# A change to a kernel

A Trainium2 kernel in raw Bass. Each change is traced through the code before it is run; then its result is given, and at the end why.

## The inputs

From the reference program:

~~~python
D_MODEL = 2048
BATCH = 1
SEQ = 256
DEPTH = 1
D_MIX = D_MODEL
D_RWKV = D_MIX // 2
RWKV_HEAD = 64
RWKV_HEADS = D_RWKV // RWKV_HEAD
D_POOL = D_MIX - D_RWKV
POOL_WINDOWS = (2, 4, 8, 16)
N_POOL_GROUPS = len(POOL_WINDOWS)
POOL_GROUP = D_POOL // N_POOL_GROUPS
DECAY_LORA = max(32, int(round(1.8 * D_RWKV ** 0.5 / 32)) * 32)
AAA_LORA = max(32, int(round(1.8 * D_RWKV ** 0.5 / 32)) * 32)
GATE_LORA = max(32, int(round(0.6 * D_RWKV ** 0.8 / 32)) * 32)
RWKV_SPLITS = (D_RWKV, 2 * D_RWKV, 3 * D_RWKV, 3 * D_RWKV + DECAY_LORA, 3 * D_RWKV + DECAY_LORA + AAA_LORA)
N_RWKV_COLS = 3 * D_RWKV + DECAY_LORA + AAA_LORA + GATE_LORA
D_IN = N_RWKV_COLS + D_POOL
D_FF = ((8 * D_MODEL // 3 + 255) // 256) * 256
CONV_WIDTH = 3
N_MOD = 6
RMS_EPS = 1e-6
GN_EPS = 64e-5
L2_EPS = 1e-12
D_CONV = D_MODEL // 2
N_HEADS = 16
N_KV_HEADS = 4
HEAD_DIM = 64
D_ATTN = N_HEADS * HEAD_DIM
D_KV = N_KV_HEADS * HEAD_DIM
WINDOW = 128
BLOCK = 128
ROPE_THETA = 10000.0
EPS = 1e-6
def setup_inputs(seed=0):
    out = dict(first_inputs(seed))
    for name, value in second_inputs(seed + 1).items():
        if name != "x":
            out[name + "_2"] = value
    return out
def setup_inputs(seed=0):
    import zlib
    import numpy as np
    out = dict(_drawn_inputs(seed))
    spreads = {}
    factors = {'a0': 3.887,
     'ln_x_w': 3.633,
     'ln_x_b': 8.0,
     'pool_b': 8.0,
     'conv_b': 7.147,
     'norm_mix_g_2': 2.962,
     'b_gate_2': 8.0,
     'sink_logits_2': 64.0,
     'norm_ffn_g_2': 14.03,
     'ffn_conv_b_2': 13.757,
     'norm_final_g_2': 7.875}
    for name, (base, spread) in spreads.items():
        noise = np.random.default_rng([zlib.crc32(name.encode()), seed]).standard_normal(out[name].shape)
        drawn = base * np.exp(spread * noise) if base else spread * noise
        out[name] = jnp.asarray(drawn.astype(out[name].dtype))
    for name, factor in factors.items():
        out[name] = (out[name] * factor).astype(out[name].dtype)
    return out
~~~

## The kernel

This version passes the check below. Parts that the changes do not touch are left out, as marked.

~~~python
from contextlib import ExitStack
import concourse.bass as bass
from concourse import mybir
ALU = mybir.AluOpType
ACT = mybir.ActivationFunctionType
AX = mybir.AxisListType
F32 = mybir.dt.float32
F32R = mybir.dt.float32r
P = 128
T = 256
DM = 2048
KT = DM // P
# ... lines 13 to 28 left out
RMS_EPS = 1e-6
# ... lines 30 to 39 left out
FIRST_CHUNK = {}
# ... lines 41 to 63 left out
RAW = [6 * KT + c for c in range(N_WEIGHT_CHUNKS)]
# ... lines 65 to 111 left out
    return HALF_STEPS.index(n) if n in HALF_STEPS else None
# ... lines 113 to 122 left out
WOUT_ORDER = (0, 1, 2, 3, 8, 9, 10, 11, 12, 13, 14, 15, 4, 5, 6, 7)
def blocks_program(nc, stream, x_in, param_in, lora_in, pool_w_in, pool_inv_in, res_in, wkv_in, att_in, out):
    with ExitStack() as ctx:
        def sb(name, shape, dt=F32):
            return ctx.enter_context(nc.sbuf_tensor(name, shape, dt))
        def sem(name):
            return ctx.enter_context(nc.semaphore(name))
# ... lines 130 to 138 left out
        gs = sb("gs", [P, 2, KT])
# ... lines 140 to 144 left out
        ssq = sb("ssq", [P, T])
        rstd = sb("rstd", [P, T])
        wssq = sb("wssq", [P, T])
        yb = sb("yb", [P, 4, T])
        ft = sb("ft", [P, 2, T])
        joined = sb("joined", [P, 2, T])
        small = sb("small", [P, 32])
# ... lines 152 to 170 left out
        mix = rec("mix", [P, KT, T])
# ... lines 172 to 194 left out
        kk, bv, t1 = yb[:, 0:2], yb[:, 2:4], ft[:, :]
# ... lines 196 to 204 left out
        gates = att("gates", [P, 2 * KT, T])
        ya2 = att("ya2", [P, NR, 2, T], F32R)
        oa2 = att("oa2", [P, NR, 2, T], F32R)
        yahi, yalo = ya2[:, :, 0], ya2[:, :, 1]
        oahi, oalo = oa2[:, :, 0], oa2[:, :, 1]
        qr = att("qr", [P, T])
        vtok = att("vtok", [P, 2, 2 * P])
# ... lines 212 to 217 stand in the diff
        rms_eps = res[:, 384:385]
        gn_eps = res[:, 385:386]
        prodmask = cw[:, 0:256]
        eye = cw[:, 640:704]
        scanmask = cw[:, 704:960]
        cos, sin = catt[:, 0:256], catt[:, 256:512]
        rot, band = catt[:, 512:640], catt[:, 640:1152]
        bank = [ctx.enter_context(nc.psum_tensor(f"bank{n}", [P, 512], F32)) for n in range(8)]
        aux, ada = bank[2], bank[3]
        work = bank[4:8]
        raw_full = [sem(f"raw_full{n}") for n in range(RING)]
        x_loaded, par_loaded, res_loaded = sem("x_loaded"), sem("par_loaded"), sem("res_loaded")
        lora_loaded, wkv_loaded = sem("lora_loaded"), sem("wkv_loaded")
        pool_loaded, att_loaded = sem("pool_loaded"), sem("att_loaded")
        out_stored = sem("out_stored")
        hi_ready, lo_ready, half_used, tile_sum = sem("hi_ready"), sem("lo_ready"), sem("half_used"), sem("tile_sum")
        token_shifted, tapped, opened, gate_ready = sem("token_shifted"), sem("tapped"), sem("opened"), sem("gate_ready")
        ada_used, ada_copied, ada_turned, mod_ready = sem("ada_used"), sem("ada_copied"), sem("ada_turned"), sem("mod_ready")
        crep_ready, derived = sem("crep_ready"), sem("derived")
        sq_ready, ssq_ready, stat_ready, std_ready = sem("sq_ready"), sem("ssq_ready"), sem("stat_ready"), sem("std_ready")
        normed, ahi_ready, a_ready = sem("normed"), sem("ahi_ready"), sem("a_ready")
        xnew = sem("xnew")
# ... lines 240 to 246 stand in the diff
        bonus_in, bonus_sum, bonus_added, prep_done = sem("bonus_in"), sem("bonus_sum"), sem("bonus_added"), sem("prep_done")
        products, products_masked, turned, tok_ready = sem("products"), sem("products_masked"), sem("turned"), sem("tok_ready")
        level_ready, level_z, level_zs, level_t, level_done = (
            sem("level_ready"), sem("level_z"), sem("level_zs"), sem("level_t"), sem("level_done"))
        state_zero, r_mm, r_ready, u_mm, u_ready = sem("state_zero"), sem("r_mm"), sem("r_ready"), sem("u_mm"), sem("u_ready")
        s_mm, s_ready, y_mm, y_ready = sem("s_mm"), sem("s_ready"), sem("y_mm"), sem("y_ready")
        mean_sum, centred, var_in, var_sum, gn_std, gn_out, mixed = (
            sem("mean_sum"), sem("centred"), sem("var_in"), sem("var_sum"), sem("gn_std"), sem("gn_out"), sem("mixed"))
        pool_z, pool_mm, pool_out = sem("pool_z"), sem("pool_mm"), sem("pool_out")
        rot_mm, roped, vt_mm, vt_ready = sem("rot_mm"), sem("roped"), sem("vt_mm"), sem("vt_ready")
        score_mm, masked, shifted, expd, divided = sem("score_mm"), sem("masked"), sem("shifted"), sem("expd"), sem("divided")
        av_mm, av_ready = sem("av_mm"), sem("av_ready")
        kk_half, kk_raw, normed_y, convolved = sem("kk_half"), sem("kk_raw"), sem("normed_y"), sem("convolved")
        yahi_ready, ya_ready, merged = sem("yahi_ready"), sem("ya_ready"), sem("merged")
        pt_mm, pt_ready, o_mm, oahi_ready, oa_ready = sem("pt_mm"), sem("pt_ready"), sem("o_mm"), sem("oahi_ready"), sem("oa_ready")
# ... lines 262 to 274 left out
        def pcol(name, n, count=1):
            return par[:, bass.ds(PCOL[name] + n, count)] if not isinstance(n, int) else par[:, PCOL[name] + n:PCOL[name] + n + count]
        def one(t, n):
            if isinstance(n, int):
                return t[:, n]
            return t[:, bass.ds(n, 1)].rearrange("p o n -> p (o n)")
        def col(t, n):
            return t[:, n:n + 1] if isinstance(n, int) else t[:, bass.ds(n, 1)]
        def flat(t):
            return t.rearrange("p a b -> p (a b)")
        def kept(t, n):
            return t[:, n:n + 2] if isinstance(n, int) else t[:, bass.ds(n, 2)]
        FILLS = ["h1", "mixed", "h2", "u1", "gmix", "u2"]
        SUMS = ["x0", "x1", "x2", "x4", "x5"]
        READ_BEFORE = {"h1": 0, "mixed": 2 * (FIRST_CHUNK["wout"]), "h2": 2 * FIRST_CHUNK["up1"],
                       "u1": 2 * FIRST_CHUNK["qkv"], "gmix": 2 * FIRST_CHUNK["ao"], "u2": 2 * FIRST_CHUNK["up2"]}
        def make_chain(eng, counter):
            now = {"n": 0, "i": 0, "per": 0, "due": 0}
            def link(ins):
                now["n"] += 1
                ins.then_inc(counter, 1)
                eng.wait_ge(counter, now["n"] + now["per"] * now["i"])
# ... lines 297 to 300 left out
            def leave(start, times):
                per = now["per"]
                now["n"] += per * start
                assert now["n"] == now["due"], f"{now['n'] - now['due']} links more in the loop's body than said"
                now["n"] += per * (times - 1)
                now["i"], now["per"] = 0, 0
# ... lines 307 to 309 left out
        def _(sp):
            sp.dma_start(par[:], param_in).then_inc(par_loaded, 16)
            sp.dma_start(res[:], res_in).then_inc(res_loaded, 16)
            def load(r):
                static, i, per = r
                four = static - PLACE[FIRST_CHUNK["wout"]]
                if 0 <= four < 4:
                    first, kt = RAW[FIRST_CHUNK["wout"]], WOUT_ORDER[4 * four]
                    src = stream[first:first + 4, :, kt * P:(kt + 4) * P].rearrange("j p n -> p j n")
                    dst = raw[:, static % RING].rearrange("p (j k) n -> p j (k n)", j=4)
                    sp.dma_start(dst, src).then_inc(raw_full[static % RING], 16)
                    return
                dst = raw[:, static % RING].rearrange("p k n -> p (k n)")
                if isinstance(i, int):
# ... lines 324 to 326 left out
                sp.dma_start(dst, src).then_inc(raw_full[static % RING], 16)
            for r in range(2):
                load((r, 0, 0))
            sp.dma_start(x[:], x_in).then_inc(x_loaded, 16)
            for r in range(2, RING):
                load((r, 0, 0))
            with sp.Fori(1, ADA0 // RING) as i:
                for q in range(RING):
                    sp.wait_ge(ada_used, RING * i + (q - 3))
                    load((q, i, RING))
            def freed(r):
                what, n = ORDER[r]
                if what == "w":
                    sp.wait_ge(lo_ready, 2 * n + 2)
                else:
                    sp.wait_ge(ada_used, (0 if what == "first" else ADA0) + n + 1)
            looped = max(LAST_ADA + RING, PLACE[FIRST_CHUNK["wout"] + 3]) + 1
            for r in range(ADA0, looped):
                freed(r - RING)
                load((r, 0, 0))
                if r == ADA0 + RING - 1:
                    sp.dma_start(lora_w[:], lora_in).then_inc(lora_loaded, 16)
                    sp.dma_start(cw[:], wkv_in).then_inc(wkv_loaded, 16)
            c0 = ORDER[looped - RING][1]
            count = (N_RAW - looped) // RING
            with sp.Fori(0, count) as i:
                for q in range(RING):
                    sp.wait_ge(lo_ready, 2 * (c0 + q) + 2 + 2 * RING * i)
                    load((looped + q, i, RING))
# ... lines 356 to 362 stand in the diff
                pe.wait_ge(lo_ready, k + 1 + dh * i)
                mm = blocks_product(k, t, blocks, pair, starts, stops, ready)
                mm.then_inc(half_used, 1)
            def blocks_product(k, t, blocks, pair, starts, stops, ready=None):
                for n, (b, kt) in enumerate(blocks):
                    if ready is not None:
                        pe.wait_ge(a_ready, ready + kt + 1)
                    wh, wl = whi[:, k % RING, b], wlo[:, k % RING, b]
                    last = n == len(blocks) - 1
                    nc.tensor.matmul(tile_bank(t), wh, flat(pair[:, kt]), start=starts and n == 0, stop=False)
                    mm = nc.tensor.matmul(small_half(t), wl, pair[:, kt, 0], start=False, stop=stops and last)
# ... lines 374 to 377 left out
            def full_half(phase, n, i, per_iter, fill=None):
# ... lines 379 to 382 left out
                ready = 16 * FILLS.index(fill) if fill is not None and n < 2 else None
                product(k, i, 2 * per_iter, t, [(b, 8 * (n % 2) + b) for b in range(8)], act2,
                        n % 2 == 0, n % 2 == 1, ready)
            def first_four(phase, order, fill):
                f = FILLS.index(fill)
                for half in range(8):
                    k = 2 * FIRST_CHUNK[phase] + half
                    pe.wait_ge(lo_ready, k + 1)
                    for n in range(4 * (half // 2), 4 * (half // 2) + 4):
                        if half % 2 == 0:
                            pe.wait_ge(a_ready, 16 * f + n + 1)
                        for j in range(2):
                            mm = blocks_product(k, FIRST_TILE[phase] + 2 * (half % 2) + j, [(4 * j + n % 4, order[n])], act2,
                                                n == 0, n == KT - 1)
                    mm.then_inc(half_used, 1)
            def ada_chunk(r, n):
                kt = n % KT
                pe.wait_ge(raw_full[r % RING], 16 * (r // RING + 1))
                if kt == 0 and n // KT:
                    pe.wait_ge(ada_copied, n // KT)
                src = raw[:, r % RING].rearrange("p k n -> p (k n)")
                for g in range(4):
                    mm = nc.tensor.matmul(ada[32 * g:32 * g + 32, :], crep[:, kt], src[:, 512 * g:512 * g + 512],
                                          start=kt == 0, stop=kt == KT - 1, tile_position=(0, 32 * g))
                mm.then_inc(ada_used, 1)
            def ada_turn(n):
                pe.wait_ge(ada_copied, n + 1)
                for b in range(4):
# ... lines 411 to 421 stand in the diff
                for kt in range(KT):
                    ada_chunk(KT * v + kt, KT * v + kt)
                if v == 0:
                    ada_turn(0)
                else:
                    pe.wait_ge(mod_ready, 1)
# ... lines 428 to 450 left out
            def hold(signal, value):
                pe.wait_ge(signal, value)
                pe.sem_inc(pe_held, 1)
# ... lines 454 to 588 left out
            def recurrence_step(n, g):
# ... lines 590 to 597 left out
                for part, steps in ((0, first), (1, then)):
                    if n in steps:
                        step, more = steps[n]
# ... lines 601 to 709 left out
            def attend(n, i, kv):
                j = 4 * kv + i
                if n == 0:
                    pe.wait_ge(roped, j + 2)
                    nc.tensor.matmul(work[0][:, 0:T], rot, one(qkv, 4 * kv + i), start=True, stop=True).then_inc(rot_mm, 1)
# ... lines 715 to 742 left out
            for kv in range(2):
# ... lines 744 to 749 left out
                with pe.Fori(1 - kv, 4) as i:
# ... lines 751 to 753 left out
            with pe.Fori(0, 4) as i:
# ... lines 755 to 764 left out
            stat("x5")
        SCALED = {"lora": 0, "wkv": 3, "up1": 3 + 6 * NGROUP, "up2": 3 + 6 * NGROUP + 2 * NF}
        @block.scalar
        def _(act):
            def cut_hi(k, i=0, dh=0, dr=0):
                if isinstance(i, int) and k + dh * i >= 2 * N_WEIGHT_CHUNKS:
# ... lines 771 to 775 left out
                nc.scalar.activation(whi[:, k % RING], raw[:, r % RING, 8 * (k % 2):8 * (k % 2) + 8], ACT.Copy)\
# ... lines 777 to 781 left out
            def std(name):
                act.wait_ge(stat_ready, SUMS.index(name) + 1)
                nc.scalar.activation(rstd[:], aux[:, 0:T], ACT.Sqrt, bias=rms_eps, scale=1.0 / DM).then_inc(std_ready, 1)
            def fill_hi(fill, shift):
                f = FILLS.index(fill)
                if READ_BEFORE[fill]:
                    act.wait_ge(half_used, READ_BEFORE[fill])
                with act.Fori(0, 4) as i:
                    for q in range(4):
                        act.wait_ge(normed, 16 * (f if f == 0 else f - 1 if f < 4 else f - 2) + q + 1 + 4 * i)
                        if shift is None:
                            nc.scalar.activation(one(ahi, 4 * i + q), yb[:, q], ACT.Copy).then_inc(ahi_ready, 1)
                        else:
                            nc.scalar.activation(one(ahi, 4 * i + q), yb[:, q], ACT.Identity, bias=col(mod[:, shift], 4 * i + q))\
# ... lines 796 to 806 stand in the diff
            act.wait_ge(x_loaded, 16)
            act.wait_ge(res_loaded, 16)
            square("x0", 0, 0, 0, x[:, 0])
            square("x0", 1, 0, 0, x[:, 1])
            with act.Fori(1, 8) as i:
                for q in range(2):
                    square("x0", q, i, 2, one(x, 2 * i + q))
            def copy_ada(n):
                act.wait_ge(ada_used, KT * (n + 1))
                if n:
                    act.wait_ge(ada_turned, n)
                nc.scalar.activation(ada_row[:], ada[:, :], ACT.Copy).then_inc(ada_copied, 1)
# ... lines 819 to 824 left out
            for n in range(2 * LORA_CHUNKS):
                lead("lora", n, 0, 0)
                if n % 2 == 1:
                    j = n // 2
                    act.wait_ge(tile_sum, j + 1)
                    nc.scalar.activation(lora_x[:, j], joined[:, j % 2], ACT.Identity, scale=om_mu[:, j:j + 1]).then_inc(scaled, 1)
# ... lines 831 to 835 left out
            def lora_decay(j):
                act.wait_ge(lora_mm, j + 1)
                for w, (dst, bias) in enumerate(((mix, "w0"), (aa, "a0"))):
                    for p in range(2):
                        nc.scalar.activation(dst[:, 2 * j + p], work[2 * (j % 2) + w][:, p * T:(p + 1) * T], ACT.Sigmoid,
                                             bias=pcol(bias, 2 * j + p)).then_inc(lora_out, 1)
            def shifted_tile(s, m):
# ... lines 843 to 852 left out
                nc.scalar.activation(dst, joined[:, t % 2], ACT.Identity, scale=col(om_mu, 3 + 8 * (m // 2) + m % 2 + 2 * s))\
# ... lines 854 to 859 left out
            def keys_out(g):
                act.wait_ge(av_mm, g + 1)
                nc.scalar.activation(av[:].rearrange("p a h t -> p (a h t)"), work[3][:, :], ACT.Copy).then_inc(av_ready, 1)
# ... lines 863 to 865 left out
            def group_std(g):
                act.wait_ge(var_sum, g + 1)
                nc.scalar.activation(flat(zmat[:]), aux[:, :], ACT.Sqrt, bias=gn_eps, scale=1.0 / HEAD).then_inc(gn_std, 1)
# ... lines 869 to 873 left out
            def decay_out(i):
                act.wait_ge(cumulated, i + 1)
                nc.scalar.activation(flat(ep[:]), flat(en[:]), ACT.Exp, scale=-EXP_HALF).then_inc(decays, 1)
                nc.scalar.activation(flat(ea[:]), flat(ea[:]), ACT.Exp, scale=-EXP_HALF).then_inc(decays, 1)
                act.wait_ge(decays, 2 + 3 * i)
                nc.scalar.activation(flat(en[:]), flat(en[:]), ACT.Exp, scale=EXP_HALF).then_inc(decays, 1)
# ... lines 880 to 882 left out
            def key_norm(i):
                act.wait_ge(kk_sum, i + 1)
                nc.scalar.activation(flat(t2[:]), aux[:, :], ACT.Sqrt).then_inc(kk_norm, 1)
# ... lines 886 to 892 left out
            def pool_outputs(j):
                act.wait_ge(pool_mm, j + 1)
                for d in range(2):
                    nc.scalar.activation(mix[:, NR + 2 * j + d], work[j % 3][:, d * T:(d + 1) * T], ACT.Identity,
                                         scale=pcol("pool_scale", 2 * j + d), bias=pbs[:, 2 * j + d:2 * j + d + 1])\
                        .then_inc(pool_out, 1)
            def mixed_high(first, count):
                nc.scalar.activation(ahi[:, first:first + count], mix[:, first:first + count], ACT.Copy).then_inc(ahi_ready, count)
# ... lines 901 to 947 left out
            def residual(phase, name, four_first=False):
# ... lines 949 to 953 left out
                with act.Fori(1 if four_first else 0, 4) as i:
                    for n in range(8):
                        lead(phase, n, i, 4)
                        if n % 2 == 1:
                            residual_square(phase, name, n // 2, i)
            def residual_square(phase, name, j, i):
# ... lines 960 to 971 stand in the diff
                    nc.scalar.activation(yb[:, j], joined[:, j % 2], ACT.Identity, scale=pcol(conv, 3 * j + tap + 12 * i),
                                         bias=pcol(bias, j + 4 * i)).then_inc(scaled, 1)
                def silu(p, i):
                    act.wait_ge(tapped, 2 * which * NF + 2 * p + 2 + 4 * i)
                    nc.scalar.activation(yb[:, 2 * p + 1], yb[:, 2 * p + 1], ACT.Silu).then_inc(silu_ready, 1)
                def high(p, i):
                    act.wait_ge(gated, which * NF + p + 1 + 2 * i)
                    nc.scalar.activation(one(ffhi, p + 2 * i), ft[:, p], ACT.Copy).then_inc(ffhi_ready, 1)
# ... lines 980 to 995 left out
                with act.Fori(1, 22) as i:
# ... lines 997 to 1000 left out
            def down(phase, name):
# ... lines 1002 to 1006 left out
                with act.Fori(0, 3) as i:
                    body(i)
                body(3)
            residual("wout", "x1", True)
            std("x1")
            fill_hi("h2", 3)
# ... lines 1013 to 1021 stand in the diff
            with act.Fori(0, 2) as i:
                for n in range(24):
                    lead("cvb", n, i, 12)
                    if n % 6 == 5:
                        act.wait_ge(opened, n // 6 + 1 + 4 * i)
                        nc.scalar.activation(one(yahi, n // 6 + 4 * i), ft[:, (n // 6) % 2], ACT.Copy).then_inc(yahi_ready, 1)
            act.wait_ge(vt_mm, 1)
            nc.scalar.activation(flat(vtok[:]), work[1][:, :], ACT.Copy).then_inc(vt_ready, 1)
            def attend(n, i, kv):
                j = 4 * kv + i
                if n == 2:
                    act.wait_ge(shifted, 2 * j + 1)
                    for e in range(2):
                        for b in range(2):
                            nc.scalar.activation(prob[:, e, b], prob[:, e, b], ACT.Exp, bias=small[:, 4 + 2 * e + b:5 + 2 * e + b],
                                                 accum_out=small[:, 12 + 2 * e + b:13 + 2 * e + b]).then_inc(expd, 1)
                    act.wait_ge(shifted, 2 * j + 2)
                    nc.scalar.activation(small[:, 8:12], small[:, 8:12], ACT.Exp).then_inc(expd, 1)
                if n == 4:
                    for e in range(2):
                        act.wait_ge(pt_mm, 2 * j + e + 1)
                        if e == 0:
                            if not isinstance(j, int) or j:
                                act.wait_ge(o_mm, j)
                        nc.scalar.activation(flat(pt[:, 2 * e:2 * e + 2]), work[1 + e][:, :], ACT.Copy).then_inc(pt_ready, 1)
                if n == 6:
                    act.wait_ge(o_mm, j + 1)
                    nc.scalar.activation(one(oahi, j), work[3][:, 0:T], ACT.Copy).then_inc(oahi_ready, 1)
            for kv in range(2):
                def body(i, kv=kv):
                    for n in range(8):
                        cut_hi(2 * FIRST_CHUNK["gates"] + 32 * kv + n + 3, i, 8, 4)
                        if n % 2 == 1:
                            j = 16 * kv + n // 2
                            act.wait_ge(tile_sum, FIRST_TILE["gates"] + j + 1 + 4 * i)
                            nc.scalar.activation(one(gates, j + 4 * i), one(gates, j + 4 * i), ACT.Sigmoid,
                                                 bias=pcol("b_gate", j + 4 * i)).then_inc(gate_ready, 1)
# ... lines 1059 to 1061 left out
                with act.Fori(1 - kv, 4) as i:
                    body(i)
            act.wait_ge(half_used, READ_BEFORE["gmix"])
            with act.Fori(0, 4) as i:
                for n in range(8):
                    lead("ao", n, i, 4)
                    if n % 2 == 1:
                        act.wait_ge(merged, n // 2 + 1 + 4 * i)
                        nc.scalar.activation(one(ahi, n // 2 + 4 * i), ft[:, (n // 2) % 2], ACT.Copy).then_inc(ahi_ready, 1)
            residual("mix", "x4")
            std("x4")
            fill_hi("u2", None)
# ... lines 1074 to 1079 stand in the diff
            def cut_lo(k, i=0, dh=0, dr=0):
                if isinstance(i, int) and k + dh * i >= 2 * N_WEIGHT_CHUNKS:
                    return
                r = PLACE[k // 2] if k // 2 < N_WEIGHT_CHUNKS else N_RAW + k // 2 - N_WEIGHT_CHUNKS
                dve.wait_ge(hi_ready, k + 1 + dh * i)
                nc.vector.tensor_tensor(wlo[:, k % RING], raw[:, r % RING, 8 * (k % 2):8 * (k % 2) + 8],
# ... lines 1086 to 1090 left out
            def join(dst, phase, j, i=0, per=0):
                dve.wait_ge(half_used, 2 * FIRST_CHUNK[phase] + (j + 1) * HALVES[phase] + HALVES[phase] * per * i)
                halves = tile_bank(FIRST_TILE[phase] + j).rearrange("p (h t) -> p t h", h=2)
                nc.vector.tensor_reduce(dst, halves, AX.X, ALU.add).then_inc(tile_sum, 1)
            def reciprocal_std(name):
                dve.wait_ge(std_ready, SUMS.index(name) + 1)
                link(nc.vector.reciprocal(rstd[:], rstd[:]))
            def fill_lo(fill, scale, shift, rstd=rstd):
                f = FILLS.index(fill)
                u = f if f == 0 else f - 1 if f < 4 else f - 2
                def normed_tile(q, i):
                    if not (isinstance(i, int) and i == 0):
                        dve.wait_ge(a_ready, 16 * f + q + 1 + 4 * i - 4)
                    nc.vector.scalar_tensor_tensor(out=yb[:, q], in0=one(x, q + 4 * i), scalar=scale(q + 4 * i), in1=rstd[:],
                                                   op0=ALU.mult, op1=ALU.mult).then_inc(normed, 1)
                def low_tile(q, i):
                    dve.wait_ge(normed, 16 * u + q + 1 + 4 * i)
                    dve.wait_ge(ahi_ready, 16 * f + q + 1 + 4 * i)
                    nc.vector.scalar_tensor_tensor(out=one(alo, q + 4 * i), in0=yb[:, q],
                                                   scalar=0.0 if shift is None else col(mod[:, shift], q + 4 * i),
                                                   in1=one(ahi, q + 4 * i).bitcast(F32), op0=ALU.add, op1=ALU.subtract)\
                        .then_inc(a_ready, 1)
                def four(i):
                    normed_tile(0, i)
                    normed_tile(1, i)
                    for q in range(4):
                        if q < 2:
                            normed_tile(q + 2, i)
                        low_tile(q, i)
                four(0)
                with dve.Fori(1, 4) as i:
                    four(i)
            dve.wait_ge(par_loaded, 16)
            nc.vector.tensor_scalar(om_mu[:], pcol("mu", 0, 27), -1.0, 1.0, ALU.mult, ALU.add).then_inc(derived, 1)
            nc.vector.tensor_scalar(om_ka[:], pcol("k_a", 0, NR), -1.0, 1.0, ALU.mult, ALU.add).then_inc(derived, 1)
            nc.vector.tensor_tensor(pbs[:], pcol("pool_b", 0, NR), pcol("pool_scale", 0, NR), ALU.mult).then_inc(derived, 1)
            dve.wait_ge(derived, 3)
            def mod_columns(n):
# ... lines 1129 to 1131 left out
                bias = pcol("b_ada", KT * n, KT).rearrange("p (g b) -> p g b", g=4)
                nc.vector.tensor_tensor(dst, src, bias, ALU.add).then_inc(mod_ready, 1)
# ... lines 1134 to 1144 left out
            def token_shift(dst, t, mu):
                nc.vector.scalar_tensor_tensor(out=dst[:, 1:T], in0=joined[:, t % 2, 0:T - 1], scalar=mu, in1=dst[:, 1:T],
                                               op0=ALU.mult, op1=ALU.add).then_inc(token_shifted, 1)
# ... lines 1148 to 1153 left out
            def preparation(n, i):
# ... lines 1155 to 1163 left out
                if n == 4 + 2 * late:
                    dve.wait_ge(token_shifted, LORA_CHUNKS + 2 + 6 * i)
                    nc.vector.tensor_scalar(kk[:, 0], kraw[:, 0], pcol("k_k", 2 * i), None, ALU.mult).then_inc(kk_half, 1)
                    dve.wait_ge(kk_half, i + 1)
                    nc.vector.tensor_scalar(kk[:, 1], kraw[:, 1], pcol("k_k", 2 * i + 1), None, ALU.mult).then_inc(kk_raw, 1)
# ... lines 1169 to 1198 left out
            def bonus_value(i):
                dve.wait_ge(bonus_sum, i + 1)
                dve.wait_ge(token_shifted, LORA_CHUNKS + 6 + 6 * i)
                nc.vector.tensor_tensor(bv, aux[:, :].rearrange("p (a t) -> p a t", a=2), vraw[:], ALU.mult).then_inc(bonus_added, 1)
            def masked_products(g):
                for b in range(4):
                    dve.wait_ge(products, 4 * g + b + 1)
                    nc.vector.tensor_tensor(nb[:, 2 * b:2 * b + 2].rearrange("p m w t -> p m (w t)"),
                                            work[b][:, :].rearrange("p (m x) -> p m x", m=2),
                                            prodmask.unsqueeze(1).to_broadcast([P, 2, 256]), ALU.mult).then_inc(products_masked, 1)
# ... lines 1209 to 1211 left out
            def level_start(g):
# ... lines 1213 to 1215 left out
                nc.vector.tensor_tensor(tinvt[:], mats(work[3]), eyes, ALU.add).then_inc(level_done, 1)
# ... lines 1217 to 1219 left out
            def level_add(g, level):
                dve.wait_ge(level_t, 9 * g + 2 * level - 1)
                if level < 5:
                    nc.vector.tensor_tensor(tinvt[:], tinvt[:], mats(work[2]), ALU.add).then_inc(level_done, 1)
                    dve.wait_ge(level_t, 9 * g + 2 * level)
                    link(nc.vector.tensor_tensor(tinv[:], tinv[:], mats(work[1]), ALU.add))
                else:
                    nc.vector.tensor_tensor(tinv[:], tinv[:], mats(work[1]), ALU.add).then_inc(level_done, 1)
            def r_out(g, c):
# ... lines 1229 to 1232 left out
                nc.vector.tensor_tensor(rs[e:e + 64], work[0][e:e + 64, 0:256].rearrange("p (h t) -> p h t", h=4),
                                        av[e:e + 64, c // 2], ALU.add).then_inc(r_ready, 1)
# ... lines 1235 to 1247 left out
            def centre(g):
                dve.wait_ge(mean_sum, g + 1)
                nc.vector.scalar_tensor_tensor(out=flat(t2[:]), in0=aux[:, :], scalar=-1.0 / HEAD, in1=flat(t2[:]), op0=ALU.mult,
                                               op1=ALU.add).then_inc(centred, 1)
# ... lines 1252 to 1337 left out
            def mixed_low(first, count, at):
                dve.wait_ge(ahi_ready, 16 * FILLS.index("mixed") + at + count)
# ... lines 1340 to 1350 left out
            def residual_tile(phase, j, i, scale):
                t = FIRST_TILE[phase] + j
                dst = one(x, j + 4 * i)
                def add(half):
                    if scale is None:
                        return nc.vector.tensor_tensor(dst, half, dst, ALU.add)
                    return nc.vector.scalar_tensor_tensor(out=dst, in0=half, scalar=col(mod[:, scale], j + 4 * i), in1=dst,
                                                          op0=ALU.mult, op1=ALU.add)
                link(add(small_half(t)))
                add(large_half(t)).then_inc(tile_sum, 1)
# ... lines 1361 to 1375 left out
            def up(phase, conv, taps, which):
                def gate(p, i):
                    dve.wait_ge(silu_ready, which * NF + p + 1 + 2 * i)
                    nc.vector.tensor_tensor(ft[:, p], yb[:, 2 * p + 1], yb[:, 2 * p], ALU.mult).then_inc(gated, 1)
                def low(p, i):
                    dve.wait_ge(ffhi_ready, which * NF + p + 1 + 2 * i)
                    nc.vector.tensor_tensor(one(fflo, p + 2 * i), ft[:, p], one(ffhi, p + 2 * i).bitcast(F32),
                                            ALU.subtract).then_inc(ff_ready, 1)
                def taps_of(j, i):
                    dve.wait_ge(scaled, SCALED[phase] + j + 1 + 4 * i)
                    for m, (tap, back) in enumerate(taps):
                        dst, src = (slice(back, T), slice(0, T - back)) if back > 0 else (slice(0, T + back), slice(-back, T))
                        ins = nc.vector.scalar_tensor_tensor(out=yb[:, j, dst], in0=joined[:, j % 2, src],
                                                             scalar=pcol(conv, 3 * j + tap + 12 * i), in1=yb[:, j, dst],
                                                             op0=ALU.mult, op1=ALU.add)
# ... lines 1391 to 1393 left out
                def body(i, first=False):
                    for n in range(8):
                        lead(phase, n, i, 4)
                        if n % 2 == 1:
                            join(joined[:, n // 2 % 2], phase, n // 2, i, 4)
# ... lines 1399 to 1411 left out
                with dve.Fori(1, 22) as i:
                    enter(i, 1, 4)
                    body(i)
                    leave(1, 21)
# ... lines 1416 to 1418 left out
            def down(phase, scale):
                def body(i):
                    for j in range(4):
                        for n in range(6 * j, 6 * j + 6):
                            lead(phase, n, i, 12)
                        done(phase, 6 * j + 5, i, 12)
                        residual_tile(phase, j, i, scale)
                with dve.Fori(0, 3) as i:
                    enter(i, 0, 4)
# ... lines 1428 to 1452 stand in the diff
                enter(i, 0, 12)
                for n in range(24):
                    lead("cvb", n, i, 12)
                    j = n // 6
                    t = FIRST_TILE["cvb"] + n // 2
                    if n % 2 == 1:
                        join(yb[:, 0] if n % 6 == 1 else yb[:, 3], "cvb", n // 2, i, 12)
                        dve.wait_ge(tile_sum, t + 1 + 12 * i)
                    if n % 6 == 3:
                        link(nc.vector.tensor_tensor(yb[:, 1], yb[:, 3], yb[:, 0], ALU.mult))
                        cvj = 3 * j + 12 * i
                        link(nc.vector.tensor_scalar(yb[:, 2], yb[:, 1], pcol("conv_a_w", cvj + 1), None, ALU.mult))
                        link(nc.vector.scalar_tensor_tensor(out=yb[:, 2, 1:T], in0=yb[:, 1, 0:T - 1], scalar=pcol("conv_a_w", cvj),
                                                            in1=yb[:, 2, 1:T], op0=ALU.mult, op1=ALU.add))
                        nc.vector.scalar_tensor_tensor(out=yb[:, 2, 0:T - 1], in0=yb[:, 1, 1:T], scalar=pcol("conv_a_w", cvj + 2),
                                                       in1=yb[:, 2, 0:T - 1], op0=ALU.mult, op1=ALU.add).then_inc(convolved, 1)
                    if n % 6 == 5:
                        dve.wait_ge(convolved, j + 1 + 4 * i)
                        nc.vector.tensor_tensor(ft[:, j % 2], yb[:, 3], yb[:, 2], ALU.mult).then_inc(opened, 1)
                        dve.wait_ge(yahi_ready, j + 1 + 4 * i)
                        nc.vector.tensor_tensor(one(yalo, j + 4 * i), ft[:, j % 2], one(yahi, j + 4 * i).bitcast(F32), ALU.subtract)\
                            .then_inc(ya_ready, 1)
                leave(0, 2)
            def rope(dst, src, turned_bank):
                link(nc.vector.tensor_tensor(turned_rot, turned_bank, sin, ALU.mult))
                link(nc.vector.tensor_tensor(dst, src, cos, ALU.mult))
                nc.vector.tensor_tensor(dst, dst, turned_rot, ALU.add).then_inc(roped, 1)
            turned_rot = ft[:, 0]
# ... lines 1481 to 1487 left out
            def attend(n, i, kv):
                j = 4 * kv + i
                if n == 0:
                    dve.wait_ge(rot_mm, j + 2)
                    if not isinstance(j, int) or j:
                        dve.wait_ge(score_mm, 2 * j)
                    dve.wait_ge(roped, j + 2)
                    rope(qr[:], one(qkv, 4 * kv + i), work[0][:, 0:T])
                if n == 1:
                    for e in range(2):
                        dve.wait_ge(score_mm, 2 * j + e + 1)
                        if e == 0 and (not isinstance(j, int) or j):
                            dve.wait_ge(pt_mm, 2 * j)
                        nc.vector.scalar_tensor_tensor(out=flat(prob[:, e]), in0=work[1 + e][:, :], scalar=HEAD ** -0.5, in1=band,
                                                       op0=ALU.mult, op1=ALU.add).then_inc(masked, 1)
# ... lines 1503 to 1507 left out
                    nc.vector.tensor_scalar(small[:, 4:8], small[:, 0:4], -1.0, None, ALU.mult).then_inc(shifted, 1)
                    nc.vector.tensor_tensor(small[:, 8:12].rearrange("p (e b) -> p e b", e=2), sink, m, ALU.subtract).then_inc(shifted, 1)
                if n == 3:
                    dve.wait_ge(expd, 5 * j + 5)
                    link(nc.vector.tensor_tensor(small[:, 12:16], small[:, 12:16], small[:, 8:12], ALU.add))
                    link(nc.vector.reciprocal(small[:, 12:16], small[:, 12:16]))
                    for m in range(4):
                        ins = nc.vector.tensor_scalar(prob[:, m // 2, m % 2], prob[:, m // 2, m % 2], small[:, 12 + m:13 + m], None,
# ... lines 1516 to 1519 left out
                if n == 6:
                    dve.wait_ge(oahi_ready, j + 1)
                    nc.vector.tensor_tensor(one(oalo, j), work[3][:, 0:T], one(oahi, j).bitcast(F32), ALU.subtract).then_inc(oa_ready, 1)
            for kv in range(2):
                def body(i, kv=kv):
                    for n in range(8):
                        cut_lo(2 * FIRST_CHUNK["gates"] + 32 * kv + n + 2, i, 8, 4)
                        if n % 2 == 1:
                            j = 16 * kv + n // 2
                            join(one(gates, j + 4 * i), "gates", j, i, 4)
# ... lines 1530 to 1532 left out
                with dve.Fori(1 - kv, 4) as i:
                    enter(i, 1 - kv, 9)
                    body(i)
                    leave(1 - kv, 3 + kv)
            dve.wait_ge(gate_ready, 2 * KT)
            with dve.Fori(0, 4) as i:
                enter(i, 0, 8)
                for n in range(8):
                    lead("ao", n, i, 4)
                    t = FIRST_TILE["ao"] + n
                    ct = n // 2 + 4 * i
                    part = (n // 2) % 2
                    join(yb[:, 2 * part + n % 2], "ao", n, i, 8)
                    dve.wait_ge(tile_sum, t + 1 + 8 * i)
                    link(nc.vector.tensor_tensor(yb[:, 2 * part + n % 2], yb[:, 2 * part + n % 2], one(gates, ct + KT * (n % 2)),
                                                 ALU.mult))
                    if n % 2 == 1:
                        nc.vector.tensor_tensor(ft[:, part], yb[:, 2 * part], yb[:, 2 * part + 1], ALU.add).then_inc(merged, 1)
                        dve.wait_ge(ahi_ready, 16 * FILLS.index("gmix") + n // 2 + 1 + 4 * i)
                        nc.vector.tensor_tensor(one(alo, ct), ft[:, part], one(ahi, ct).bitcast(F32), ALU.subtract).then_inc(a_ready, 1)
                leave(0, 4)
            residual("mix", None)
            reciprocal_std("x4")
            fill_lo("u2", lambda n: pcol("norm_ffn_g", n), None)
# ... lines 1557 to 1563 stand in the diff
            def sum_squares(name):
                s = SUMS.index(name)
                if s:
                    pool.wait_ge(stat_ready, s)
# ... lines 1568 to 1582 stand in the diff
                    pool.wait_ge(y_mm, 4 * g)
                    pool.sem_inc(pool_held, 1)
                nc.gpsimd.memset(state[:, 0], 0.0).then_inc(state_zero, 1)
                pool.wait_ge(products_masked, 4 * g + 4)
                for level in range(6):
                    if level >= 2:
                        pool.wait_ge(level_z, 6 * g + level - 1)
                        pool.wait_ge(level_done, 6 * g + level - 1)
                    mask = cw[:, 256 + CH * level:256 + CH * (level + 1)].unsqueeze(1).to_broadcast([P, 8, CH])
                    nc.gpsimd.tensor_tensor(bm[:, level % 2], nb[:, :, 0], mask, ALU.mult).then_inc(level_ready, 1)
            levels(0)
            with pool.Fori(1, NGROUP) as i:
# ... lines 1595 to 1598 left out
            for j in range(NPOOL):
# ... lines 1600 to 1604 left out
                for level in range(j + 1):
                    step = 1 << level
                    link(nc.gpsimd.tensor_tensor(dst[:, :, 16:16 + T], src[:, :, 16:16 + T], src[:, :, 16 - step:16 + T - step], ALU.add))
                    src, dst = dst, src
                link(nc.gpsimd.tensor_tensor(dst[:, :, 16:16 + T], src[:, :, 16:16 + T],
                                             pool_inv[:, j].unsqueeze(1).to_broadcast([P, 2, T]), ALU.mult))
                nc.gpsimd.tensor_tensor(u, dst[:, :, 16:16 + T], u, ALU.subtract).then_inc(pool_z, 1)
# ... lines 1612 to 1619 stand in the diff
    import numpy as np
    return np.ascontiguousarray(v.reshape(-1, 128).T)
def _chunks(w):
    k, n = w.shape
    return w.reshape(k // 128, 128, n // 128, 128).transpose(2, 1, 0, 3).reshape(n // 128, 128, k)
def _down_chunks(w):
# ... lines 1626 to 1638 left out
def _constants():
# ... lines 1640 to 1642 left out
    res = np.concatenate([np.eye(128), np.ones((128, 128)), p // 64 == j // 64, np.full((128, 1), RMS_EPS),
# ... lines 1644 to 1661 left out
def kernel(**inputs):
# ... lines 1663 to 1673 left out
    ada = a["w_ada"][0].reshape(KT, 128, 6, DM).transpose(2, 0, 1, 3).reshape(6 * KT, 128, DM)
# ... lines 1675 to 1740 left out
~~~

## The check

Each version is built for the chip and then run in the instruction-level simulator with its race detector on. The run must end, and the outputs must be finite and agree with the reference within bounds. A version can fail by a data race, a semaphore race, a deadlock, NaN or inf, wrong values, a read of memory that it has not written, or a refusal by the build. The simulator fills memory that was never written with NaN and refuses most reads of bytes that still belong to an earlier tile. The race detector takes semaphore waits and drains, with what follows from them, as order. Queue order serves between TensorE's matmuls and transposes, except in the row-tile case below; on another engine it does not order a compute instruction's write after an earlier compute instruction's read, whatever the distance. It also counts as data races, when nothing orders them, two engines on one PSUM bank and 32-partition quadrant, reads included; two matmuls from different row tiles of one tiling mode into one bank and quadrant; and two Pool instructions in which different Q7 cores both read or both write the same 16 partitions, the cores being counted from each operand's start partition. A wait on an engine's compute instruction covers its earlier compute instructions. Most reads of SBUF or PSUM bytes last written under another tensor's name are refused, padding included.

## Change 1, to the kernel above

~~~diff
--- before.py
+++ after.py
@@ -212,6 +212,8 @@
         prob = att("prob", [P, 2, 2, T])
         catt = att("catt", [P, N_CATT])
         pt = yb
+        eps_sum = joined[:, 0, 0:P]
+        eps_twice = small[:, 24:25]
         ident = res[:, 0:128]
         ones = res[:, 128:256]
         headones = res[:, 256:384]
@@ -240,7 +242,7 @@
         scaled, gated, silu_ready = sem("scaled"), sem("gated"), sem("silu_ready")
         ffhi_ready, ff_ready = sem("ffhi_ready"), sem("ff_ready")
         dve_chain, pool_chain = sem("dve_chain"), sem("pool_chain")
-        second_mean, second_std = sem("second_mean"), sem("second_std")
+        twice_ready, twice_std, constants, weighed = sem("twice_ready"), sem("twice_std"), sem("constants"), sem("weighed")
         pe_held, pool_held = sem("pe_held"), sem("pool_held")
         lora_act, lora_mm, lora_out = sem("lora_act"), sem("lora_mm"), sem("lora_out")
         cumulated, decays, kk_sq, kk_sum, kk_norm = sem("cumulated"), sem("decays"), sem("kk_sq"), sem("kk_sum"), sem("kk_norm")
@@ -356,7 +358,10 @@
             for q in range((N_RAW - looped) % RING):
                 sp.wait_ge(lo_ready, 2 * (c0 + q) + 2 + 2 * RING * count)
                 load((looped + q + RING * count, 0, 0))
-            sp.wait_ge(out_stored, 16)
+            for q in range(0, 4, 2):
+                sp.wait_ge(xnew, KT + q + 1)
+                sp.dma_start(out[:, 4 * q:4 * q + 4], x[:, 4 * q:4 * q + 4]).then_inc(out_stored, 16)
+            sp.wait_ge(out_stored, 16 * 4)
         @block.tensor
         def _(pe):
             def product(k, i, dh, t, blocks, pair, starts, stops, ready=None):
@@ -411,11 +416,18 @@
                     mm = nc.tensor.transpose(aux[:, b * P:(b + 1) * P], ada_row[:, b * P:(b + 1) * P], ident)
                 mm.then_inc(ada_turned, 1)
             def stat(name):
-                pe.wait_ge(ssq_ready, 17 * (SUMS.index(name) + 1))
-                mm = nc.tensor.matmul(aux[:, 0:T], ones, ssq[:], start=True, stop=True)
+                n = SUMS.index(name)
+                pe.wait_ge(ssq_ready, 16 * (n + 1))
                 if name == "x2":
-                    mm = nc.tensor.matmul(aux[:, T:2 * T], ones, wssq[:], start=True, stop=True)
-                mm.then_inc(stat_ready, 1)
+                    pe.wait_ge(constants, 1)
+                    nc.tensor.matmul(ada[:, 0:T], ones, wssq[:], start=True, stop=False)
+                    nc.tensor.matmul(ada[:, 0:T], eps_sum, ssq[:], start=False, stop=False)
+                    pe.wait_ge(sq_ready, 16 * (n + 1))
+                    nc.tensor.matmul(ada[:, 0:T], ones, yb[:, 1], start=False, stop=False)
+                    nc.tensor.matmul(ada[:, 0:T], eps_sum, ft[:, 1], start=False, stop=True).then_inc(twice_ready, 1)
+                nc.tensor.matmul(aux[:, 0:T], ones, ssq[:], start=True, stop=False)
+                pe.wait_ge(sq_ready, 16 * (n + 1))
+                nc.tensor.matmul(aux[:, 0:T], ones, ft[:, 1], start=False, stop=True).then_inc(stat_ready, 1)
             pe.wait_ge(res_loaded, 16)
             pe.wait_ge(crep_ready, 1)
             for v in range(2):
@@ -796,11 +808,8 @@
                                 .then_inc(ahi_ready, 1)
             def square(name, ct, i, step, source):
                 s = SUMS.index(name)
-                if isinstance(i, int) and ct + step * i < 2:
-                    if s:
-                        act.wait_ge(ssq_ready, 17 * s)
-                else:
-                    act.wait_ge(ssq_ready, 17 * s + ct + step * i)
+                if not isinstance(i, int) or ct + step * i >= 2:
+                    act.wait_ge(ssq_ready, 16 * s + ct + step * i)
                 nc.scalar.activation(ft[:, ct % 2], source, ACT.Square).then_inc(sq_ready, 1)
             act.wait_ge(par_loaded, 16)
             nc.scalar.activation(crep[:], par[:, 0:KT].unsqueeze(2).to_broadcast([P, KT, 32]), ACT.Silu).then_inc(crep_ready, 1)
@@ -960,12 +969,16 @@
                 act.wait_ge(tile_sum, FIRST_TILE[phase] + j + 1 + 4 * i)
                 s = SUMS.index(name)
                 if j < 2 and isinstance(i, int) and i == 0:
-                    act.wait_ge(ssq_ready, 17 * s)
+                    act.wait_ge(stat_ready, s)
                 else:
-                    act.wait_ge(ssq_ready, 17 * s + j + 4 * i)
+                    act.wait_ge(ssq_ready, 16 * s + j + 4 * i)
                 if name == "x2":
                     nc.scalar.activation(yb[:, j % 2], one(x, j + 4 * i), ACT.Square, scale=pcol("norm_f_g", j + 4 * i))
                 nc.scalar.activation(ft[:, j % 2], one(x, j + 4 * i), ACT.Square).then_inc(sq_ready, 1)
+                if name == "x5":
+                    act.wait_ge(sq_ready, 16 * s + j + 1 + 4 * i)
+                    nc.scalar.activation(one(x, j + 4 * i), one(x, j + 4 * i), ACT.Copy, scale=pcol("norm_final_g", j + 4 * i))\
+                        .then_inc(weighed, 1)
             def up(phase, conv, bias, tap, which):
                 def tap_tile(j, i):
                     act.wait_ge(tile_sum, FIRST_TILE[phase] + j + 1 + 4 * i)
@@ -1013,9 +1026,9 @@
             up("up1", "conv_w", "conv_b", 2, 0)
             down("down1", "x2")
             act.dma_start(catt[:], att_in).then_inc(att_loaded, 16)
+            act.wait_ge(twice_ready, 1)
+            nc.scalar.activation(wssq[:], ada[:, 0:T], ACT.Sqrt, bias=eps_twice, scale=1.0 / DM).then_inc(twice_std, 1)
             std("x2")
-            act.wait_ge(second_mean, 1)
-            nc.scalar.activation(wssq[:], wssq[:], ACT.Sqrt, bias=rms_eps, scale=1.0 / DM).then_inc(second_std, 1)
             fill_hi("u1", None)
             for n in range(24):
                 lead("qkv", n, 0, 0)
@@ -1074,6 +1087,9 @@
             up("up2", "conv2_w", "conv2_b", 1, 1)
             down("down2", "x5")
             std("x5")
+            for q in range(1, 4, 2):
+                act.wait_ge(xnew, KT + q + 1)
+                act.dma_start(out[:, 4 * q:4 * q + 4], x[:, 4 * q:4 * q + 4]).then_inc(out_stored, 16)
         @block.vector
         def _(dve):
             link, enter, leave = make_chain(dve, dve_chain)
@@ -1428,25 +1444,27 @@
                     body(i)
                     leave(0, 3)
                 body(3)
-            def scaled_x(name):
-                for kt in range(KT):
-                    nc.vector.scalar_tensor_tensor(out=x[:, kt], in0=x[:, kt], scalar=pcol(name, kt), in1=rstd[:],
-                                                   op0=ALU.mult, op1=ALU.mult).then_inc(xnew, 1)
+            def scaled_x(name, kt):
+                nc.vector.scalar_tensor_tensor(out=x[:, kt], in0=x[:, kt], scalar=pcol(name, kt), in1=rstd[:],
+                                               op0=ALU.mult, op1=ALU.mult).then_inc(xnew, 1)
             residual("wout", 2, True)
             reciprocal_std("x1")
             fill_lo("h2", lambda n: col(gs[:, 1], n), 3)
             up("up1", "conv_w", ((1, 1), (0, 2)), 0)
+            nc.vector.memset(eps_sum, RMS_EPS).then_inc(derived, 1)
+            nc.vector.memset(eps_twice, RMS_EPS * RMS_EPS).then_inc(derived, 1)
+            link(nc.vector.tensor_tensor(gs[:, 0], pcol("norm_f_g", 0, KT), pcol("norm_mix_g", 0, KT), ALU.mult))
+            dve.wait_ge(derived, 5)
+            dve.sem_inc(constants, 1)
             down("down1", 5)
+            dve.wait_ge(twice_std, 1)
+            link(nc.vector.reciprocal(wssq[:], wssq[:]))
+            fill_lo("u1", lambda n: col(gs[:, 0], n), None, wssq)
             reciprocal_std("x2")
-            link(nc.vector.tensor_tensor(wssq[:], aux[:, T:2 * T], rstd[:], ALU.mult))
-            nc.vector.tensor_tensor(wssq[:], wssq[:], rstd[:], ALU.mult).then_inc(second_mean, 1)
-            scaled_x("norm_f_g")
-            dve.wait_ge(second_std, 1)
-            link(nc.vector.reciprocal(wssq[:], wssq[:]))
-            dve.wait_ge(xnew, KT)
-            fill_lo("u1", lambda n: pcol("norm_mix_g", n), None, wssq)
             for n in range(24):
                 lead("qkv", n, 0, 0)
+                if n < KT:
+                    scaled_x("norm_f_g", n)
                 if n % 2 == 1:
                     join(qkv[:, n // 2], "qkv", n // 2)
             with dve.Fori(0, 2) as i:
@@ -1557,7 +1575,10 @@
             up("up2", "conv2_w", ((0, 1), (2, -1)), 1)
             down("down2", None)
             reciprocal_std("x5")
-            scaled_x("norm_final_g")
+            dve.wait_ge(weighed, KT)
+            for q in range(4):
+                nc.vector.tensor_tensor(x[:, 4 * q:4 * q + 4], x[:, 4 * q:4 * q + 4],
+                                        rstd[:].unsqueeze(1).to_broadcast([P, 4, T]), ALU.mult).then_inc(xnew, 1)
         @block.gpsimd
         def _(pool):
             link, enter, leave = make_chain(pool, pool_chain)
@@ -1568,15 +1589,18 @@
                 if name == "x2":
                     link(nc.gpsimd.memset(wssq[:], 0.0))
                 nc.gpsimd.memset(ssq[:], 0.0).then_inc(ssq_ready, 1)
-                with pool.Fori(0, 8) as i:
+                def add(q, i):
+                    pool.wait_ge(sq_ready, 16 * s + q + 1 + 2 * i)
+                    if name == "x2":
+                        link(nc.gpsimd.tensor_tensor(wssq[:], wssq[:], yb[:, q], ALU.add))
+                    pool.wait_ge(ssq_ready, 16 * s + q + 1 + 2 * i)
+                    nc.gpsimd.tensor_tensor(ssq[:], ssq[:], ft[:, q], ALU.add).then_inc(ssq_ready, 1)
+                with pool.Fori(0, 7) as i:
                     enter(i, 0, 2 if name == "x2" else 0)
-                    for q in range(2):
-                        pool.wait_ge(sq_ready, 16 * s + q + 1 + 2 * i)
-                        if name == "x2":
-                            link(nc.gpsimd.tensor_tensor(wssq[:], wssq[:], yb[:, q], ALU.add))
-                        pool.wait_ge(ssq_ready, 17 * s + q + 1 + 2 * i)
-                        nc.gpsimd.tensor_tensor(ssq[:], ssq[:], ft[:, q], ALU.add).then_inc(ssq_ready, 1)
-                    leave(0, 8)
+                    add(0, i)
+                    add(1, i)
+                    leave(0, 7)
+                add(0, 7)
             sum_squares("x0")
             def levels(g):
                 if not isinstance(g, int) or g:
@@ -1612,8 +1636,6 @@
                 pool.wait_ge(pool_z, j + 1)
             for name in ("x1", "x2", "x4", "x5"):
                 sum_squares(name)
-            pool.wait_ge(xnew, 2 * KT)
-            pool.dma_start(out, x[:]).then_inc(out_stored, 16)
 def build(nc, args):
     blocks_program(nc, *args)
 def _columns(v):
~~~

### Trace

1. Hunks in order.
 - Names: `eps_sum` = `joined[:, 0, 0:P]`, `eps_twice` = `small[:, 24:25]`.
 - Semaphores: `twice_ready`, `twice_std`, `constants`, `weighed` replace `second_mean`, `second_std`.
 - SP: two output DMAs (q = 0, 2), then a wait for 64.
 - PE `stat`: waits for 16 increments per sum, the last square taken directly from `ft[:, 1]`; for x2 four matmuls into `ada` (bank 3).
 - ACT `square`/`residual_square`: base 16*s, and `stat_ready` at the start; for x5 a weighed copy in place.
 - ACT: `twice_std` Sqrt; two output DMAs.
 - DVE: memsets, `gs[:, 0]` rewrite, `fill_lo("u1")` before `scaled_x`, `scaled_x` inside the qkv loop; x5 scaling by fours.
 - Pool: 15 adds per sum; its output DMA is removed.

2. Sum counts. Per name Pool increments `ssq_ready` once for the memset and 15 times for adds (7 trips of two, then `add(0, 7)`), 16 in all. Add for tile t waits 16s+t+1: memset plus t adds, matching. Last is t = 14, giving 16s+16, which is what `stat` awaits. `sq_ready` gets 16 per name, so 16(n+1) is the last square, in `ft[:, 1]` (tile 15 is odd). The ones-matmul of both adds to the full sum, `start=True` first and `start=False` second into the same columns. Counts close.

3. Reuse of `ft`. Square t writes slot t%2 after `ssq_ready` 16s+t, i.e. memset plus t-1 adds, so add t-2 is done. For t=2: 16s+2, memset and add 0. For t=15: 16s+15, add 13 done. First two tiles wait `stat_ready >= s`: stat s-1's last matmul done, including its read of `ft[:,1]`. For x0 no wait is needed. For x2, `yb[:,1]` is read by an earlier matmul on PE, covered by the later `stat_ready`. Pool memset waits `stat_ready, s`. Closed.

4. Does `sq_ready` 16(n+1) order the x2 `yb[:, 1]` write? The `yb` activation has no increment but precedes the `ft` square on ACT; a wait on an engine's compute instruction covers its earlier compute instructions. Tile t's `yb` slot is rewritten after add t-2 finishes, and the wssq link precedes that add. The link chain in Pool: two per trip, `enter(i, 0, 2)`, then `leave(0, 7)`, then one static link in `add(0, 7)`. `leave` gives n += 2*0, checks due, and adds 2*6; the body contributed 2, so 14, then 15. Is wssq complete before PE reads it? Link 15 precedes the final ssq add, covered.

5. `eps_sum` lives in `joined[:, 0, 0:P]`. Does anything write `joined` between the memset and stat x2? The memset follows `up("up1")` on DVE; `down` uses `residual_tile`, straight to `x`, not `joined`. Do earlier readers of `joined[:, 0]` finish? ACT's last `tap_tile` reads it, awaited by `taps_of` through `scaled`; the DVE taps' own reads precede `tapped`, then ACT's `silu`, `silu_ready`, and `gate` on DVE waits it. The last `gate` for p=1 covers `tapped` for both tiles of the pair, while j=0,2 use `joined[:,0]` and are earlier. So the write follows completed reads, given the omitted end of `up` drains. After stat x2, the next `joined` writer is `up2` (the qkv and cvb phases write `qkv` and `yb`), far past x2's stat. PE's read of eps_sum is covered through `twice_ready`.

6. The `constants` gate. `derived` had 3 increments at the start; two memsets make 5. Is `derived` also used elsewhere with a wait on other counts? Printed: `dve.wait_ge(derived, 3)`; other increments stand in omitted lines, if any. Is `derived` waited on by other engines at 3? Those are already passed or monotone. `gs` derivations at 1134-1144 may use `link` or `derived`; printed lines cannot tell. `constants` from `dve.sem_inc` after `wait_ge(derived, 5)` means the memsets are complete. If omitted lines added to `derived`, 5 could be met early; nothing printed shows it.

7. Math. Original: second mean = mean of (x*g*r)^2 = W r²/DM, r² = 1/(S/DM+eps); with second eps. rstd2 = 1/sqrt(W r²/DM + eps). Combined r*rstd2 = 1/sqrt(W/DM + eps*(S/DM+eps)) = 1/sqrt((W + eps*S)/DM + eps²). `ada` receives ones·W plus eps_sum·S, including tile 15 through `yb[:,1]` and `ft[:,1]`; scale 1/DM, bias eps². Correct. `gs[:,0]` = norm_f_g*norm_mix_g, with unscaled x. Correct. `eps_twice` is 1e-12 as fp32, representable.
 Is `gs[:, 0]` free? Its earlier reader is the h1 `fill_lo` on DVE, long before, with later waits on PE's work over `a_ready`. The `link` makes the write complete.

8. `ada` is bank 3. Is it used in that interval by others? `tile_bank` and `small_half` are omitted; in that interval banks 0, 1 presumably, but bank 2 is `aux` and bank 3 is `ada`, whose modulations by 6*KT chunks end at `LAST_ADA`. Readers of it under the name `ada`: ACT copies at `ada_copied`, finished before the modulation columns are turned. ACT reads `ada` after `twice_ready`; PE's next writer would be omitted. `small[:, 24:25]` is disjoint from 0:16 printed.

9. `fill_lo("u1")` reads `x` and writes `yb`, `alo`. `wssq` overwritten by ACT's Sqrt after `twice_ready`, which covers PE's reads of it; Pool's accesses are before `ssq_ready`. DVE reciprocal waits `twice_std`. `normed_tile(0..1, 0)` writes `yb[:, 0]` and `yb[:,1]`: PE's read of `yb[:, 1]` is before `twice_ready`; Pool's read of `yb[:, 0]` precedes it too. `yb[:, 2:4]` is last used in up1. ACT order: Sqrt for twice, then `std("x2")` waits `stat_ready` 3, then `fill_hi`, which waits `normed`. No cycle: PE's `stat_ready` needs nothing from DVE that comes after `down("down1", 5)`.

10. Does `rstd` have a conflict? ACT `std("x2")` writes rstd after DVE's fill h2 reads, long ordered. DVE `reciprocal_std` waits `std_ready`. `scaled_x` in the qkv loop: x[:, n] rewritten after fill u1's reads; DVE against DVE reads needs completion: `low_tile` waits `normed` through 16u+16, so all `normed_tile` instructions completed. ACT's squares of x2 are earlier than `std("x2")`. The `reciprocal_std` comes after fill on DVE while PE does qkv. `scaled_x` writes `xnew` with no later DVE wait printed; previously `xnew, KT` was awaited before fill u1.

11. Who reads x next? `residual("mix")` on DVE adds to x through `residual_tile`: reading and writing x[:, j]. Write `scaled_x` to read needs completion order. Between them stand many DVE instructions, `link`s with `wait_ge(dve_chain)`: a link later on DVE covers earlier instructions ("a wait on an engine's compute instruction covers its earlier compute instructions"). The cvb loop's links run before `mix`. Closed.

12. x5. `residual_square` on ACT: Square waits `tile_sum`, then the copy waits its own `sq_ready` 16s+j+1+4i, count 64+t+1, since s = 4. The copy writes x[:, t] in place, after DVE's residual is done by `tile_sum`. No other engine reads x then. DVE waits `weighed >= 16` and `reciprocal_std("x5")` waited `std_ready` 5. `SUMS` indices: x0 0, x1 1, x2 2, x4 3, x5 4; correct. The product x*g*rstd matches. The broadcast `rstd[:].unsqueeze(1)` reads [P,1→4,T], the same idiom as `prodmask`.

13. Output. `xnew` is 16 + q + 1: q=0 17 on SP, q=1 18 on ACT, q=2 19 on SP, q=3 20 on ACT. `xnew` increments are all DVE, in order. Four DMAs of 16 give 64 on `out_stored`, increments from two queues on one semaphore but awaited only at the full total. `out` is sliced `[:, 4q:4q+4]`, which the former `pool.dma_start(out, x[:])` fits as [P, KT, T]. SP ends its loads before; no wait cycle.

14. Semaphore mixing: `sq_ready` only ACT, `ssq_ready` only Pool, `derived` only DVE. Matmul fp32 operands `eps_sum`, `ft`, `yb` are F32, as `ones` is; `rstd` Sqrt is in PSUM `aux`. In `stat`, `aux` start=True: bank 2 is earlier read by ACT `std`; for x2 the previous reader, std("x1"), is covered by later fill chains. Previously x2 used both halves; now less.
 Bank collision: PE writes `aux` while ACT reads `ada`, different banks.

15. Weighing. The riskiest access is `eps_sum` inside `joined`, closed by `dve.wait_ge(derived, 5)` with `constants` and by `down` not touching `joined`. Residual risk sits in omitted lines, chiefly the tail of `up` and the uses of `derived`. No printed fault was found, so the forecast is that the version passes.

Verdict before the run: it passes the check (chance of passing: 77 in 100).

### Result

The version passed the check. It also gave the right result on a Trainium2 chip.

## Why change 1 passed

A near version failed with a data race:

~~~text
PsumBankConflict: PSUM bank conflict (core 0): Activation READ(bank2) and the earlier PE WRITE(bank2) both use PSUM bank 2, partitions 0-31, and nothing orders them: the earlier instruction is PE instruction #7866 and engine Activation is only synchronized with PE instructions through #7864.
Prior Instruction I-5089 :  PE Matmult wait:S[sq_ready]>=48 out=[dt.float32@bank2_set:[[512, 128], [1, 256]]] in=[dt.float32@ft_set+256:[[512, 128], [1, 256]], dt.float32@res_set+128:[[386, 128], [1, 128]]] start_tensor_calc=False stop_tensor_calc=True tile_size=(128, 128) tile_position=(0, 0)  update:S[stat_ready]++1
[cut]
~~~

From that version to this one:

~~~diff
--- before.py
+++ after.py
@@ -421,9 +421,9 @@
                 if name == "x2":
                     pe.wait_ge(constants, 1)
-                    nc.tensor.matmul(aux[:, T:2 * T], ones, wssq[:], start=True, stop=False)
-                    nc.tensor.matmul(aux[:, T:2 * T], eps_sum, ssq[:], start=False, stop=False)
+                    nc.tensor.matmul(ada[:, 0:T], ones, wssq[:], start=True, stop=False)
+                    nc.tensor.matmul(ada[:, 0:T], eps_sum, ssq[:], start=False, stop=False)
                     pe.wait_ge(sq_ready, 16 * (n + 1))
-                    nc.tensor.matmul(aux[:, T:2 * T], ones, yb[:, 1], start=False, stop=False)
-                    nc.tensor.matmul(aux[:, T:2 * T], eps_sum, ft[:, 1], start=False, stop=True).then_inc(twice_ready, 1)
+                    nc.tensor.matmul(ada[:, 0:T], ones, yb[:, 1], start=False, stop=False)
+                    nc.tensor.matmul(ada[:, 0:T], eps_sum, ft[:, 1], start=False, stop=True).then_inc(twice_ready, 1)
                 nc.tensor.matmul(aux[:, 0:T], ones, ssq[:], start=True, stop=False)
                 pe.wait_ge(sq_ready, 16 * (n + 1))
@@ -1028,5 +1028,5 @@
             act.dma_start(catt[:], att_in).then_inc(att_loaded, 16)
             act.wait_ge(twice_ready, 1)
-            nc.scalar.activation(wssq[:], aux[:, T:2 * T], ACT.Sqrt, bias=eps_twice, scale=1.0 / DM).then_inc(twice_std, 1)
+            nc.scalar.activation(wssq[:], ada[:, 0:T], ACT.Sqrt, bias=eps_twice, scale=1.0 / DM).then_inc(twice_std, 1)
             std("x2")
             fill_hi("u1", None)
~~~

The likeliest break was the early release of the second mean. `stat` now signals `twice_ready` before it issues the two `aux[:, 0:T]` matmuls, so ACT's Sqrt into `wssq` may run while PE still writes bank 2. It is safe because that sum lies in `ada`, bank 3: `nc.scalar.activation(wssq[:], ada[:, 0:T], ACT.Sqrt, ...)`.

The near version held the sum in `aux[:, T:2 * T]`. The message shows ACT reading bank 2, ordered only through PE #7864, against PE #7866, the `ft`/`ones` matmul that increments `stat_ready`. The reader is not printed in full; it is likely that Sqrt, and #7864 likely the matmul that increments `twice_ready`. `std("x2")` waits for `stat_ready`, so it would be ordered.

The rule is in the message and the PSUM page: two engines on one bank and quadrant need an order, even at disjoint columns. The Trainium skill says the chip raises `PSUM_COLLISION`; the near version on a chip was not run.

Before the change both x2 sums shared `aux`, but `stat_ready` sat on the last matmul, so no reader started before PE had finished. The other new risk is `eps_sum` inside `joined`: `dve.wait_ge(derived, 5)` and `constants` hold PE's read of it behind the memset, and `down` does not touch `joined`.

The trace in hindsight. The forecast was right. Step 14 decided it in one line: "PE writes `aux` while ACT reads `ada`, different banks"; step 15 still ranked `eps_sum` as the riskiest access.

Step 4 is false in "so 14, then 15": `link(nc.gpsimd.memset(wssq[:], 0.0))` is a link too, so this sum makes 15 after the loop and 16 after `add(0, 7)`, on top of earlier Pool links. The ordering it drew still holds.

Step 3 is false in "First two tiles wait `stat_ready >= s`": that branch needs an `i` that is a Python int, and `residual("mix", "x4")` starts at a loop register (`act.Fori(0, 4)`), so its first two tiles wait for `ssq_ready` at 16s and 16s+1; the loop in `down` also starts at a register. The slots are still safe: PE reads only `ft[:, 1]`, and 16s+1 is the Pool memset, which follows `pool.wait_ge(stat_ready, s)`.

Step 8's "banks 0, 1 presumably" was a guess. Steps 5 and 6 leaned on left-out lines (the tail of `up`, other increments of `derived`), as did step 7's "earlier reader" of `gs[:, 0]`. The pass shows no fault from those in the run.

To carry over. When a signal is moved from the last matmul of a PSUM bank to an earlier one, check whether PE still writes that bank and quadrant after the signal, since the reader it releases then needs another bank or quadrant, or an order between it and those writes, even at disjoint columns.
